# A change to a kernel

A Trainium2 kernel in raw Bass. Each change is traced through the code before it is run; then its result is given, and at the end why.

## The inputs

From the reference program:

~~~python
D_MODEL = 1024
BATCH = 1
SEQ = 512
DEPTH = 1
CHUNK = 64
N_META = 16
PAD = CHUNK - N_META
A_KDIM = 128
A_HEADS = D_MODEL // A_KDIM
A_FDIM = A_HEADS * A_KDIM
A_WIDTH = D_MODEL // 2
A_VDIM = A_WIDTH // A_HEADS
POOL_WINDOWS = (2, 4, 8, 16)
B_GROUPS = 4
B_WIDTH = D_MODEL // 2
B_GDIM = B_WIDTH // B_GROUPS
N_BRANCH = 2
SPLITS = (A_FDIM, 2 * A_FDIM, 2 * A_FDIM + A_WIDTH, 2 * A_FDIM + 2 * A_WIDTH,
          2 * A_FDIM + 2 * A_WIDTH + B_WIDTH, 2 * A_FDIM + 2 * A_WIDTH + B_WIDTH + D_MODEL)
IN_COLS = 2 * A_FDIM + 2 * A_WIDTH + B_WIDTH + N_BRANCH * D_MODEL
D_FF = ((8 * D_MODEL // 3 + 127) // 128) * 128
CONV_W = 3
EPS = 1e-6
DEPTH_2 = 2
HEAD_DIM = 64
N_Q_HEADS = 12
N_KV_HEADS_A = 4
N_MEM_HEADS = 4
N_MEM = 256
MIX_WIDTH = (N_Q_HEADS + N_MEM_HEADS) * HEAD_DIM
W_IN_A = (N_Q_HEADS + 2 * N_KV_HEADS_A + N_MEM_HEADS) * HEAD_DIM
W_IN_B = (3 * N_Q_HEADS + N_MEM_HEADS) * HEAD_DIM
WINDOW = 128
BLOCK = 128
GRID_W = 64
NA_ROWS_MAX = 8
NA_COLS = 16
def setup_inputs(seed=0):
    out = dict(first_inputs(seed))
    for name, value in second_inputs(seed + 1).items():
        if name != "x":
            out[name + "_2"] = value
    return out
def setup_inputs(seed=0):
    import zlib
    import numpy as np
    out = dict(_drawn_inputs(seed))
    spreads = {}
    factors = {'b_f': 8.0,
     'head_norm_g': 2.733,
     'conv_b': 8.0,
     'norm_mix_2': 6.479,
     'norm_ffn_2': 2.726,
     'norm_mem_2': 8.0,
     'norm_final_2': 2.875,
     'sink_a_2': 4.831}
    for name, (base, spread) in spreads.items():
        noise = np.random.default_rng([zlib.crc32(name.encode()), seed]).standard_normal(out[name].shape)
        drawn = base * np.exp(spread * noise) if base else spread * noise
        out[name] = __import__('jax').numpy.asarray(drawn.astype(out[name].dtype))
    for name, factor in factors.items():
        out[name] = (out[name] * factor).astype(out[name].dtype)
    return out
~~~

## The kernel

This version passes the check below. Parts that the changes do not touch are left out, as marked.

~~~python
from contextlib import ExitStack
import concourse.bass as bass
from concourse import mybir
from concourse.alu_op_type import AluOpType as ALU
ACT = mybir.ActivationFunctionType
AX = mybir.AxisListType
F32 = mybir.dt.float32
F32R = mybir.dt.float32r
U8 = mybir.dt.uint8
P = 128
D = 1024
KD = D // P
SEQ = 512
# ... lines 14 to 18 left out
EPS = 1e-6
# ... lines 20 to 24 left out
CHUNKS = SEQ // P
# ... lines 26 to 30 left out
HD = 64
VS = HD + 1
QH = 12
KVA = 4
MH = 4
AH = QH + MH
# ... lines 37 to 42 left out
UNIT = KD * P
def columns():
    at, n = {}, 0
# ... lines 46 to 48 left out
        at[name] = n
# ... lines 50 to 53 left out
    at, n = {}, 0
    for name, width in (("ident", P), ("ones", P), ("eps", 1), ("slopes", QH), ("pair_ones", P), ("restart", T1),
                        ("first_counts", 64)):
        at[name] = n
# ... lines 58 to 60 left out
def build(nc, t):
    pc, cc = columns(), constant_columns()
    ctx = ExitStack()
    with ctx:
# ... lines 65 to 67 left out
        def sb(at, name, shape, dt=F32):
# ... lines 69 to 93 left out
        at = [region]
# ... lines 95 to 102 left out
        at = [first_rows]
# ... lines 104 to 109 left out
        at = [scratch]
        sq = [sb(at, f"sq{i}", [P, T1]) for i in range(2)]
        acc = sb(at, "acc", [P, T1])
# ... lines 113 to 118 left out
        at = [scratch + 5 * 4 * T1]
# ... lines 120 to 122 left out
        at = [region + 2 * HEADS * 4 * T1]
        mix_hi = sb(at, "mix_hi", [P, KD, T1], F32R)
        mix_lo = sb(at, "mix_lo", [P, KD, T1], F32R)
        at = [region]
# ... lines 127 to 137 left out
        at = [k_lo_unused]
# ... lines 139 to 145 left out
        out_rows = sb([ffn_end], "out_rows", [P, CHUNKS, D])
        at = [scratch + 5 * 4 * T1]
# ... lines 148 to 157 left out
        at = [region]
        q_pair = sb(at, "q_pair", [P, AH, SEQ], F32R)
        y_heads = sb([region], "y_heads", [P, AH, SEQ])
# ... lines 161 to 172 left out
        at = [fixed[0] - 2 * 4 * KD * T1]
# ... lines 174 to 181 left out
        at = [scratch]
# ... lines 183 to 199 left out
        ps = [ctx.enter_context(nc.psum_tensor(f"ps{i}", [P, 2, 512], F32)) for i in range(4)]
# ... lines 201 to 210 left out
        ident = con[:, cc["ident"]:cc["ident"] + P]
        ones = con[:, cc["ones"]:cc["ones"] + P]
# ... lines 213 to 265 left out
            def at(self, name, count):
                return self.sems[name], count + self.base[name]
# ... lines 268 to 295 left out
        last = stage("last", "sq", "acc", "z", "turned", "rows", "add", "sum", "root", "inv", "out_dve", "out_pool", "out_act")
# ... lines 297 to 311 left out
        UNITS, WIDTHS = {}, []
# ... lines 313 to 352 left out
        def memory_bank(m, c=0):
            i, b = (2, m % 4) if m % 4 < 2 else ((3, 1)[m // 4], c)
            return ps[i][:, b, 0:NMEM]
# ... lines 356 to 362 stand in the diff
            return x.rearrange("p (h d) -> p h d", d=HD)
        def v_bank(l, half, c):
            if l == 0 or half:
# ... lines 366 to 372 stand in the diff
            i, b = (2, 1) if half else (2 + m % 4 // 2, m % 2)
            return ps[i][:, b, :]
        def last_z(m):
            return (ur, vr)[m % 2]
        def last_scale(c):
            return stat[:, 5, c:c + 1]
# ... lines 379 to 384 left out
        def head_steps(eng, step, first=0):
            for h in range(first, AH + 3):
# ... lines 387 to 414 left out
        def _(sp):
# ... lines 416 to 513 left out
            for c in range(CHUNKS):
                sp.wait_ge(last[("out_dve", "out_pool")[c % 2]], c // 2 + 1)
                sp.wait_ge(last["out_act"], c + 1)
                sp.dma_start(t["out"][0, c * P:(c + 1) * P, :], out_rows[:, c, :]).then_inc(out_sent, 16)
            sp.wait_ge(out_sent, 16 * CHUNKS)
        @block.gpsimd
        def _(pool):
# ... lines 521 to 569 left out
            def low(src, hi, lo, done):
                pool.tensor_tensor(lo, src, hi.bitcast(F32), ALU.subtract).then_inc(done, 1)
# ... lines 572 to 574 left out
            with pool.Fori(0, 4) as i:
                for s in range(2):
                    m = 2 * i + s
                    pool.wait_ge(brs["hi"], m + 1)
                    low(late(zt[s]), late(mix_hi[:, m, :]), late(mix_lo[:, m, :]), brs["lo"])
# ... lines 580 to 588 left out
            for x, heads in ((v_tok, QH), (mv, MH)):
                for c in range(4):
                    pool.memset(x[:, c, :].rearrange("p (h d) -> p h d", h=heads)[:, :, HD:VS], 1.0)\
# ... lines 592 to 617 left out
                    biases(h, h // 3, h % 3)
                ffn_low(ffn2[l], SEQ)
            pool.wait_ge(last["rows"], KD - 1)
# ... lines 621 to 627 stand in the diff
            def split_hi(n, s, width=UNIT):
                act.wait_ge(w_loaded[s], (n - s) * 8 + 16)
                act.wait_ge(used, n + 1)
                act.activation(w_hi[s][:, 0:width], raw[s][:, 0:width], ACT.Copy).then_inc(hi_done, 1)
# ... lines 632 to 634 left out
            act.activation(meta_square[:, :], meta_rows[:, :], ACT.Square, accum_out=stat[0:META, 6, 0:1])\
               .then_inc(n1["sq"], 1)
            def row_squares(c):
                act.wait_ge(x_loaded[c], 16)
                act.activation(z_rows[:, c, :], x_rows[:, c, :], ACT.Square, accum_out=stat[:, 6, c + 1:c + 2])\
                   .then_inc(n1["sq"], 1)
            def row_root(first, count, done):
                act.wait_ge(n1["inv"], done + 1)
# ... lines 643 to 646 left out
            act.activation(H[:, :, 0:META], ps[3][:, 0, 0:KD * META].rearrange("p (k t) -> p k t", k=KD), ACT.Copy)\
# ... lines 648 to 653 left out
            split_hi(0, 0)
            act.wait_ge(n1["inv"], 12)
            act.activation(z_rows[:, 2, 0:D // 2], x_rows[:, 2, 0:D // 2], ACT.Identity, scale=first_scale(3))\
               .then_inc(n1["rows_act"], 1)
            act.wait_ge(n1["meta_z"], 2)
            act.activation(z_hi[:, :, 0:META], z_meta[:, :, :], ACT.Copy).then_inc(n1["hi"], 1)
            act.wait_ge(par_loaded, 16)
            for k in range(KD):
                act.wait_ge(n1["turned"], k + 1)
                act.activation(z_hi[:, k, META:], z_bank(k), ACT.Identity, scale=vec("norm1", k))\
                   .then_inc(n1["hi"], 1)
            split_hi(1, 1)
# ... lines 666 to 674 left out
            def late_scale(s, tokens, into=row_scale):
                act.wait_ge(*s.at("wide", 1))
                act.activation(shaped(tokens, into), psv(tokens, 3), ACT.Copy).then_inc(s["copied"], 1)
# ... lines 678 to 709 left out
            act.activation(V0[:, :], ps[1][0:META, 0, :], ACT.Copy).then_inc(ps_free[1], 1)
            act.activation(V[:, 0:2, :], ps[2][:, :, :], ACT.Copy).then_inc(vs["act"], 1)
            split_hi(n + 5, 1)
            n = UNITS["pinog"]
            with act.Fori(0, 2) as i:
                for s in range(2):
                    split_hi(n + 2 * i + s + 2, s)
                    act.wait_ge(used, n + 2 * i + s + 3)
                    act.activation(two(pin[:, 2 * i + s, PADC:]), out528(s), ACT.Copy).then_inc(ps_free[s], 1)
# ... lines 719 to 740 left out
            def head(h):
# ... lines 742 to 751 left out
                act.activation(two(late(gates[:, h, :])), out516(0), ACT.Copy).then_inc(ps_free[0], 1)
# ... lines 753 to 766 left out
                act.activation(kdt[0:META, 0, :], ps[2][0:META, 1, 0:P], ACT.Copy).then_inc(mx["kdt"], 1)
                act.activation(kdt[:, 1:, :], chunked(ps[2][:, 1, P:], 3), ACT.Copy).then_inc(mx["kdt"], 1)
# ... lines 769 to 771 left out
                if h in (4, 6):
                    act.wait_ge(oas["z"], h // 2 - 1)
                    for g in (h - 4, h - 3):
                        act.activation(late(pin_hi[g]), late(pin[:, g, PADC:]), ACT.Copy).then_inc(oas["hi"], 1)
                act.wait_ge(used, n + 2 * h + 4)
                act.activation(two(late(gates[:, HEADS + h, :])), out516(1), ACT.Copy).then_inc(ps_free[1], 1)
                if h + 1 < HEADS:
                    split_hi(n + 2 * h + 3, 1)
            def taken(p):
                act.wait_ge(mx["o"], 2 * p + 3)
                act.activation(qf[:, 4 * p, META:], ps[3][:, 0, :], ACT.Copy).then_inc(mx["o_read"], 1)
                act.activation(qf[:, 4 * p, QLO:META], ps[3][:, 1, 96:96 + META - QLO], ACT.Copy).then_inc(mx["o_read"], 1)
            def squared(p):
                act.wait_ge(mx["o_read"], 2 * p + 3)
                act.activation(late(qf[:, 4 * p + 1, :]), late(qf[:, 4 * p, :]), ACT.Square).then_inc(oas["sq"], 1)
            def inverse(p, i):
# ... lines 788 to 791 left out
                act.activation(late(qf[:, 4 * p + 2, :]), late(qf[:, 4 * p + 2, :]), ACT.Exp, scale=-0.5).then_inc(oas["inv"], 1)
# ... lines 793 to 795 left out
            for p in range(3):
                act.wait_ge(oas["z"], p + 1)
                act.activation(late(z_hi[:, p, :]), late(qf[:, 4 * p, :]), ACT.Copy).then_inc(oas["hi"], 1)
# ... lines 799 to 803 left out
            act.activation(late(z_hi[:, 3, :]), late(qf[:, 12, :]), ACT.Copy).then_inc(oas["hi"], 1)
            n = UNITS["branch"]
            for i in range(4):
                for s in range(2):
# ... lines 808 to 813 left out
                    act.activation(late(mix_hi[:, m, :]), late(zt[s]), ACT.Copy).then_inc(brs["hi"], 1)
            def residual_squares(name, tokens, sems, g=None, g2=None, order=None):
                n, freed = UNITS[name], FREED[name]
                def one(m, s, width):
                    if sems:
                        act.wait_ge(ps_free[s], freed[s] + 2 + m // 2)
                        hi, x, square = z_tile(z_hi, m, tokens), h_tile(tokens, m), sq[s][:, 0:tokens]
                        if order:
# ... lines 822 to 824 left out
                            for to, blocks in turned_blocks(z):
                                done = act.activation(to, x[:, blocks], ACT.Identity, scale=g(m))
                            done.then_inc(sems["z"], 1)
                            act.wait_ge(*sems.at("z", m + 1))
                            act.activation(hi, z, ACT.Copy).then_inc(sems["z_hi"], 1)
                            for to, blocks in turned_blocks(square):
                                done = act.activation(to, x[:, blocks], ACT.Square)
                            done.then_inc(sems["sq"], 1)
                        else:
                            if g:
                                act.activation(hi, x, ACT.Identity, scale=g(m)).then_inc(sems["z_hi"], 1)
                            act.activation(square, x, ACT.Square).then_inc(sems["sq"], 1)
                        if g2:
                            act.activation((ur, vr)[s][:, 0:tokens], x, ACT.Square, scale=g2(m))\
                               .then_inc(sems["sq"], 1)
# ... lines 840 to 865 left out
            def merged_squares():
                n, freed, sums = UNITS["down_b"], FREED["down_b"], norm_a0
                for u, (kind, m) in enumerate(MERGED):
                    act.wait_ge(used, n + u + 3)
                    split_hi(n + u + 2, (n + u) % 2, WIDTHS[n + u + 2])
                    if kind == "down":
# ... lines 872 to 876 left out
                        if m >= 2:
                            act.wait_ge(*sums.at("acc", 2 * m))
                        act.activation(sq[i][:, 0:SEQ], x, ACT.Square).then_inc(sums["sq"], 1)
                        act.activation((ur, vr)[i][:, 0:SEQ], x, ACT.Square, scale=vec("final_g", m))\
                           .then_inc(sums["sq"], 1)
                    elif m % 4 < 2:
                        head = MH * (m // 4) + 2 * (m % 4)
                        for i in range(2):
                            for j in range(2):
                                x = act.activation(mk_raw[j * HD:(j + 1) * HD, head + i, :],
                                                   memory_bank(m)[i * HD:(i + 1) * HD, :], ACT.Copy)
# ... lines 888 to 893 left out
            def last_squares():
                n, freed = UNITS["down1_b"], FREED["down1_b"]
                def rows(m):
                    act.wait_ge(last["turned"], m + 1)
                    act.activation(out_rows[:, :, m * P:(m + 1) * P],
                                   last_bank(m).rearrange("p (c f) -> p c f", c=CHUNKS), ACT.Copy)\
                       .then_inc(last["rows"], 1)
                act.preload_act_table_set("sqrt_and_others")
                for m in range(KD - 1):
                    s = m % 2
                    act.wait_ge(ps_free[s], freed[s] + 2 + m // 2)
                    if m >= 2:
                        act.wait_ge(last["acc"], m)
                    act.activation(sq[s][:, 0:SEQ], H[:, m, META:], ACT.Square).then_inc(last["sq"], 1)
                    if m >= 2:
                        act.wait_ge(last["turned"], m - 1)
                    act.activation(last_z(m)[:, 0:SEQ], H[:, m, META:], ACT.Identity, scale=vec("out_g", m))\
                       .then_inc(last["z"], 1)
                    if m < 6:
                        split_hi(n + m + 2, s, SLOT)
# ... lines 914 to 916 left out
                for half in range(2):
                    lo = half * HALF_SEQ
                    act.wait_ge(last["add"], half + 1)
                    act.activation(sq[1][:, lo:lo + HALF_SEQ], H[:, KD - 1, META + lo:META + lo + HALF_SEQ],
                                   ACT.Square).then_inc(last["sq"], 1)
                    act.wait_ge(last["inv"], 6 * half + 1)
                    act.activation(stat[:, 1, 2 * half:2 * half + 2], stat[:, 0, 2 * half:2 * half + 2], ACT.Sqrt)\
                       .then_inc(last["root"], 1)
                    act.wait_ge(last["turned"], KD + half)
# ... lines 926 to 931 stand in the diff
                for b, half in enumerate("ab"):
                    name = f"up{tag}_{half}"
                    n = UNITS[name]
                    if b and before:
                        before()
                    def body(j, width, first=False):
# ... lines 938 to 940 left out
                        split_hi(n + 2 * j + 2, 0, width)
# ... lines 942 to 949 left out
                        split_hi(n + 2 * j + 3, 1, width)
                        act.wait_ge(*s.at("g", jj + 1))
                        act.activation(g_hi[:, j, 0:tokens], gv[:, 0:tokens], ACT.Copy).then_inc(s["hi"], 1)
# ... lines 953 to 969 left out
            def layer(l):
                n, freed = UNITS[f"qk{l}"], FREED[f"qk{l}"]
                queries, keys, s = 6, (2, 6)[l], atts[l]
                def rounded_heads(m):
# ... lines 974 to 979 left out
                    if l and (m < queries or m >= queries + keys):
                        for to, of in TURNED:
                            done = act.activation(hi[:, :, to], tile[:, :, of], ACT.Copy)
                    else:
                        done = act.activation(hi, tile, ACT.Copy)
                    done.then_inc(s["q_hi"], 1)
                for m in range(queries + keys + 2):
# ... lines 987 to 991 left out
                    split_hi(n + m + 2, half, WIDTHS[n + m + 2])
                    if m == 0 and l == 1:
                        late_scale(norm_a[l], SEQ, att_scale)
                    elif m == 0:
                        act.wait_ge(*norm_a0.at("wide", 2))
                        act.activation(att_scale[:, 0:SEQ], ps[3][:, 1, :], ACT.Copy).then_inc(norm_a0["copied"], 1)
# ... lines 998 to 1000 left out
                    for j in range(2):
                        heads = ps[half][j * HD:(j + 1) * HD, 0:1, :]
                        if queries <= m < queries + keys:
                            for rows in (slice(0, HD), slice(HD, P)):
                                x = act.activation(scaled_heads[half][rows, j:j + 1, :], heads, ACT.Copy)
                        else:
                            x = act.activation(scaled_heads[half][0:HD, j:j + 1, :], heads, ACT.Copy, scale=HD ** -0.5)
                    x.then_inc(ps_free[half], 1)
                    if m == 3:
                        act.wait_ge(mem_keys, 4)
                        act.activation(mk_hi[:, :, :], mk_raw[:, MH * l:MH * l + MH, :], ACT.Copy).then_inc(s["mk_hi"], 1)
                rounded_heads(queries + keys + 1)
                n = UNITS[f"v{l}"]
                def values_taken(half, count, width):
                    act.wait_ge(used, n + count * (half + 1) + 2)
                    for c in range(2):
                        x = act.activation(values_of(v_tok[:, c, :], half * width // HD, width // HD),
                                           by_head(v_bank(l, half, c)[:, 0:width]), ACT.Identity, scale=token_scale(l, c))
# ... lines 1019 to 1024 left out
                           .then_inc(s["exp"], 1)
                def copy(h, memory, b):
                    _, width = span(memory, b, l)
# ... lines 1028 to 1040 stand in the diff
                            act.activation(sink_exp[(r + 2) % 3][:, :], neg_max[(r + 2) % 3][:, :], ACT.Exp,
                                           bias=vec("sink", h - 1))
                        exps(h - 1, (r + 2) % 3, memory, (0,))
# ... lines 1044 to 1049 stand in the diff
                    count, width = ((2, KVA * HD), (4, 384))[l]
                    final = half == (0, 1)[l]
                    for i in range(count):
                        m = count * half + i
                        if i == count - 1:
                            if final:
                                step(1, 1, 1, 0)
                            values_taken(half, count, width)
# ... lines 1058 to 1066 stand in the diff
                else:
                    ffn("1", SEQ, ffn2[1], None, norm_f1)
            layer(0)
            layer(1)
        @block.vector
        def _(dve):
            def split_lo(n, s, width=UNIT):
                dve.wait_ge(hi_done, n + 1)
                dve.tensor_tensor(w_lo[s][:, 0:width], raw[s][:, 0:width], w_hi[s][:, 0:width].bitcast(F32),
                                  ALU.subtract).then_inc(lo_done, 1)
# ... lines 1077 to 1084 left out
            def row_inverse(first, count, done, squared):
                v, root, y, yy, f, better = (stat[:, i, first:first + count] for i in range(6))
                dve.wait_ge(n1["sq"], squared)
                dve.tensor_scalar(v, stat[:, 6, first:first + count], 1.0 / D, EPS, ALU.mult, ALU.add)\
                   .then_inc(n1["inv"], 1)
                dve.wait_ge(n1["root"], 1 + done // 6)
                dve.reciprocal(y, root).then_inc(n1["inv"], 1)
                dve.wait_ge(n1["inv"], done + 2)
                dve.tensor_tensor(yy, y, y, ALU.mult).then_inc(n1["inv"], 1)
                dve.wait_ge(n1["inv"], done + 3)
                dve.tensor_tensor(f, yy, v, ALU.mult).then_inc(n1["inv"], 1)
                dve.wait_ge(n1["inv"], done + 4)
                dve.tensor_scalar(f, f, -0.5, 1.5, ALU.mult, ALU.add).then_inc(n1["inv"], 1)
                dve.wait_ge(n1["inv"], done + 5)
                dve.tensor_tensor(better, y, f, ALU.mult).then_inc(n1["inv"], 1)
# ... lines 1100 to 1133 left out
            dve.tensor_tensor(lbc[:, 0, :], lb0, lbc[:, 2, :], ALU.subtract).then_inc(lb_step, 1)
            dve.tensor_tensor(lbc[:, 1, :], lb1, lbc[:, 2, :], ALU.subtract).then_inc(lb_step, 1)
            def norm_inverse(s, tokens):
# ... lines 1137 to 1139 left out
                dve.tensor_scalar(v, ps[2][0:width, 0, 0:n], 1.0 / D, EPS, ALU.mult, ALU.add).then_inc(s["inv"], 1)
# ... lines 1141 to 1143 left out
                dve.tensor_tensor(yy, y, y, ALU.mult).then_inc(s["inv"], 1)
                dve.wait_ge(*s.at("inv", 3))
                dve.tensor_tensor(f, yy, v, ALU.mult).then_inc(s["inv"], 1)
                dve.wait_ge(*s.at("inv", 4))
                dve.tensor_scalar(f, f, -0.5, 1.5, ALU.mult, ALU.add).then_inc(s["inv"], 1)
                dve.wait_ge(*s.at("inv", 5))
                dve.tensor_tensor(better, y, f, ALU.mult).then_inc(s["inv"], 1)
# ... lines 1151 to 1156 left out
            def late_inverse(s, tokens, row=0, done=1, roots=1):
# ... lines 1158 to 1161 left out
                dve.wait_ge(*s.at("inv", done + 1))
                dve.tensor_tensor(yy, y, y, ALU.mult).then_inc(s["inv"], 1)
                dve.wait_ge(*s.at("inv", done + 2))
                dve.tensor_tensor(f, yy, v, ALU.mult).then_inc(s["inv"], 1)
                dve.wait_ge(*s.at("inv", done + 3))
                dve.tensor_scalar(f, f, -0.5, 1.5, ALU.mult, ALU.add).then_inc(s["inv"], 1)
                dve.wait_ge(*s.at("inv", done + 4))
                dve.tensor_tensor(better, y, f, ALU.mult).then_inc(s["inv"], 1)
# ... lines 1170 to 1186 left out
            def less_decay(h):
                dve.wait_ge(mx["scan"], h + 2)
                dve.wait_ge(mx["log_k"], h + 1)
                dve.tensor_tensor(B[:, :], B[:, :], A[:, :], ALU.subtract).then_inc(mx["less"], 1)
# ... lines 1191 to 1210 left out
            dve.tensor_copy(exchange, ident[:, ::-1]).then_inc(vs["exchange"], 1)
# ... lines 1212 to 1265 left out
            def head(h):
# ... lines 1267 to 1291 left out
                if h in (5, 7):
                    for g in (h - 5, h - 4):
                        dve.wait_ge(oas["hi"], g + 1)
                        dve.tensor_tensor(late(pin_lo[g]), late(pin[:, g, PADC:]), late(pin_hi[g]).bitcast(F32),
                                          ALU.subtract).then_inc(oas["pin_lo"], 1)
# ... lines 1297 to 1378 left out
            def residual(name, tokens, sems, g=None, twice=False, order_in=None, order_out=None):
                n, freed = UNITS[name], FREED[name]
                if sems:
                    dve.memset(acc[:, 0:tokens], 0.0).then_inc(sems["acc"], 1)
                    if twice:
                        dve.memset(sig[:, 0:tokens], 0.0).then_inc(sems["acc"], 1)
# ... lines 1385 to 1392 left out
                def square(sums, x, done):
                    dve.wait_ge(*sems.at("sq", done + 1))
                    dve.wait_ge(*sems.at("acc", done + 1 + twice))
                    dve.tensor_tensor(sums[:, 0:tokens], sums[:, 0:tokens], x[:, 0:tokens], ALU.add)\
                       .then_inc(sems["acc"], 1)
# ... lines 1398 to 1431 left out
            def memory_split():
                for k in range(KD):
                    dve.wait_ge(mem_hi, k + 1)
                    dve.scalar_tensor_tensor(mz_lo[:, k, :], turned_memory(k), vec("mem_g", k),
                                             mz_hi[:, k, :].bitcast(F32), ALU.mult, ALU.subtract).then_inc(mem_lo, 1)
            def merged_residual():
# ... lines 1438 to 1442 left out
                    dve.tensor_tensor(stat[:, 11, 0:4], stat[:, 5, 0:4], stat[:, 5, 0:4], ALU.mult).then_inc(s["inv"], 1)
# ... lines 1444 to 1454 left out
                dve.memset(acc[:, 0:SEQ], 0.0).then_inc(s["acc"], 1)
                dve.memset(sig[:, 0:SEQ], 0.0).then_inc(s["acc"], 1)
                for u, (kind, m) in enumerate(MERGED):
# ... lines 1458 to 1462 left out
                    if kind == "down":
                        dve.wait_ge(*s.at("z_hi", m + 1))
                        dve.wait_ge(ps_free[i], freed[i] + 2 + m // 2)
                        dve.scalar_tensor_tensor(z_lo[:, m, 0:SEQ], h_tile(SEQ, m), lbc[:, 4, m:m + 1],
                                                 z_hi[:, m, 0:SEQ].bitcast(F32), ALU.mult, ALU.subtract)\
                           .then_inc(s["z_lo"], 1)
                        for j, (total, x) in enumerate(((acc, sq[i]), (sig, (ur, vr)[i]))):
                            dve.wait_ge(*s.at("sq", 2 * m + j + 1))
                            dve.wait_ge(*s.at("acc", 2 * m + j + 1))
                            dve.tensor_tensor(total[:, 0:SEQ], total[:, 0:SEQ], x[:, 0:SEQ], ALU.add)\
                               .then_inc(s["acc"], 1)
# ... lines 1474 to 1483 left out
            def last_residual():
                n = UNITS["down1_b"]
                dve.memset(acc[:, 0:SEQ], 0.0).then_inc(last["acc"], 1)
                for m in range(KD - 1):
# ... lines 1488 to 1490 left out
                    dve.wait_ge(last["sq"], m + 1)
                    dve.wait_ge(last["acc"], m + 1)
                    dve.tensor_tensor(acc[:, 0:SEQ], acc[:, 0:SEQ], sq[s][:, 0:SEQ], ALU.add).then_inc(last["acc"], 1)
                    if m < 6:
                        split_lo(n + m + 2, s, SLOT)
                for half in range(2):
# ... lines 1497 to 1499 left out
                    dve.tensor_tensor(tile, tile, ps[1][:, half, 0:HALF_SEQ], ALU.add).then_inc(last["add"], 1)
                    dve.wait_ge(last["add"], half + 1)
                    dve.wait_ge(last["turned"], KD - 2)
                    dve.tensor_scalar(last_z(KD - 1)[:, lo:lo + HALF_SEQ], tile, vec("out_g", KD - 1), 1.0,
                                      ALU.mult, ALU.mult).then_inc(last["z"], 1)
# ... lines 1505 to 1511 stand in the diff
                    dve.tensor_tensor(yy, y, y, ALU.mult).then_inc(last["inv"], 1)
                    dve.wait_ge(last["inv"], done + 3)
                    dve.tensor_tensor(f, yy, v, ALU.mult).then_inc(last["inv"], 1)
                    dve.wait_ge(last["inv"], done + 4)
                    dve.tensor_scalar(f, f, -0.5, 1.5, ALU.mult, ALU.add).then_inc(last["inv"], 1)
                    dve.wait_ge(last["inv"], done + 5)
                    dve.tensor_tensor(better, y, f, ALU.mult).then_inc(last["inv"], 1)
                    dve.wait_ge(last["inv"], done + 6)
                    dve.wait_ge(last["rows"], KD - 1)
                    dve.tensor_scalar(out_rows[:, c, 0:DONE], out_rows[:, c, 0:DONE], last_scale(c), 1.0,
                                      ALU.mult, ALU.mult).then_inc(last["out_dve"], 1)
            def ffn(tag, tokens, s, norm, own, before=None, between=None, **scales):
                for b, half in enumerate("ab"):
# ... lines 1525 to 1528 left out
                    def body(j, width, first=False):
# ... lines 1530 to 1533 left out
                        split_lo(n + 2 * j + 2, 0, width)
# ... lines 1535 to 1569 left out
                    if b == 0:
# ... lines 1571 to 1574 left out
                        if tag == "":
                            dve.wait_ge(*s.at("hi", FH))
                            dve.tensor_tensor(g_lo[:, FH - 1, 0:tokens], gv[:, 0:tokens],
                                              g_hi[:, FH - 1, 0:tokens].bitcast(F32), ALU.subtract).then_inc(s["lo"], 1)
# ... lines 1579 to 1592 left out
            def layer(l):
# ... lines 1594 to 1603 left out
                def rest_heads(m):
# ... lines 1605 to 1612 left out
                    if l and (m < first_key or m >= first_key + keys):
                        for to, of in TURNED:
                            done = dve.tensor_tensor(lo[:, :, to], tile[:, :, of], hi[:, :, to].bitcast(F32), ALU.subtract)
                    else:
                        done = dve.tensor_tensor(lo, tile, hi.bitcast(F32), ALU.subtract)
                    done.then_inc(s["q_lo"], 1)
# ... lines 1619 to 1622 left out
                for m in range(2 * pairs):
# ... lines 1624 to 1634 left out
                    if m == 4:
                        dve.wait_ge(*s.at("mk_hi", 1))
                        dve.tensor_tensor(mk_lo[:, :, :], mk_raw[:, MH * l:MH * l + MH, :], mk_hi[:, :, :].bitcast(F32),
                                          ALU.subtract).then_inc(s["mk_lo"], 1)
# ... lines 1639 to 1660 left out
                def largest(h, r, b):
                    def pairs_of(x):
                        return x.rearrange("p (j k) -> p j k", j=2)
                    dve.tensor_tensor_reduce(pairs_of(ls(r, b)[:, 0:NMEM]), pairs_of(banks(r + b)[:, 0:NMEM]),
                                             ones.rearrange("p (o k) -> p o k", o=1).to_broadcast([P, 2, P]),
# ... lines 1666 to 1679 left out
                def front_blocks(h, blocks):
                    dve.wait_ge(*s.at("bias", h + 1))
                    dve.wait_ge(*s.at("q_lo", 2 * pairs))
                    for b in blocks:
                        scored(h, b)
                        biased(h, h, b)
# ... lines 1686 to 1697 stand in the diff
                        if banded:
                            dve.wait_ge(*s.at("bias", h + 1))
                        scored(h, 0)
# ... lines 1701 to 1703 left out
                    if done:
                        y = chunked(y_bank(r), 4)
                        sums, total = y[:, :, HD:VS], row_sum[r][:, :].rearrange("p (c o) -> p c o", o=1)
                        factor = rsum[r][:, :].rearrange("p (c o) -> p c o", o=1)
                        dve.wait_ge(*s.at("y", 4 * h - 8))
                        if l == 0 and n_ - 3 < QH:
# ... lines 1710 to 1718 left out
                    if front:
                        summed(h, r, 1)
                        scored(h, 2)
# ... lines 1722 to 1729 stand in the diff
                        if banded:
                            negated(h, r)
# ... lines 1732 to 1734 left out
                for half in range((1, 2)[l]):
                    count, width = ((2, KVA * HD), (4, 384))[l]
                    final = half == (0, 1)[l]
                    for i in range(count):
# ... lines 1739 to 1747 left out
                        elif i == count - 1:
                            values_taken(half, count, width)
# ... lines 1750 to 1759 stand in the diff
                else:
                    ffn("1", SEQ, ffn2[1], None, norm_f1)
# ... lines 1762 to 1764 left out
        def _(pe):
# ... lines 1766 to 1783 left out
            def gemm(name, tokens, count, hi, lo, kt=KD, tile_ready=None, outs_of=None, after_unit=None, in_unit=None,
                     wide=0):
                n, freed = UNITS[name], FREED[name]
                def pair(i, tile_ready, outs_of=outs_of):
                    for s in range(2):
                        pe.wait_ge(ps_free[s], freed[s] + 1 + i)
                        if outs_of:
                            outs = outs_of(s)
                        else:
                            outs = outs528(s) if tokens == T1 else [(ps[s][:, 0, 0:tokens], 0, tokens)]
                        if tile_ready:
                            pe.wait_ge(lo_done, n + 2 * i + s + 3)
                            for k in range(kt):
                                if s == 0:
                                    tile_ready(k)
                                x = products(s, k, 0, hi[:, k, :], lo[:, k, :], outs, k == 0, k == kt - 1)
                                if in_unit and s == 1 and k == 3:
                                    in_unit()
                        else:
                            pe.wait_ge(hi_done, n + 2 * i + s + 1)
                            for k in range(kt):
                                rounded(s, k, 0, hi[:, k, :], lo[:, k, :], outs, k == 0)
                            pe.wait_ge(lo_done, n + 2 * i + s + 3)
                            for k in range(kt):
                                x = rest(s, k, 0, hi[:, k, :], outs, k == kt - 1)
                        x.then_inc(used, 1)
                        if after_unit and tile_ready and s == 0:
                            after_unit()
                if tile_ready:
                    pair(0, tile_ready, None if wide else outs_of)
                    for i in range(1, wide):
                        pair(i, None, None)
                    first = max(wide, 1)
                    with pe.Fori(0, count - first) as i:
                        pair(i + first, None)
                else:
                    with pe.Fori(0, count) as i:
                        pair(i, None)
# ... lines 1822 to 1847 left out
            for k in range(6):
# ... lines 1849 to 1855 left out
                z_turn(k, 3).then_inc(n1["turned"], 1)
            def first_tile(k):
                pe.wait_ge(n1["lo"], k + 2)
                if k in (1, 2):
                    for c in range(CHUNKS):
                        x = z_turn(k + 5, c)
                    x.then_inc(n1["turned"], 1)
            def norm_sum(s, tokens):
                n, width = pieces(tokens)
                pe.wait_ge(*s.at("acc", KD + 1))
# ... lines 1866 to 1869 left out
            def norm_spread(s, tokens, row=5, done=6, bank=0):
                n, width = pieces(tokens)
                pe.wait_ge(*s.at("inv", done))
# ... lines 1873 to 1978 left out
            def pair_sum(p, i):
                pe.wait_ge(oas["sq"], p + 1)
# ... lines 1981 to 2063 left out
            gemm("out", CONV, 4, mix_hi, mix_lo, KD, lambda k: pe.wait_ge(brs["lo"], k + 3), outs516)
            def ffn(tag, tokens, s, norm, between=None):
                normed = SEQ if tag else CONV
                for b, half in enumerate("ab"):
                    if b:
                        gemm(f"up{tag}_{half}", tokens, FH, z_hi, z_lo, KD, None, None if tag else conv_outs)
                    else:
                        gemm(f"up{tag}_{half}", tokens, FH, z_hi, z_lo, KD, late_tile(norm),
# ... lines 2072 to 2079 left out
                    else:
                        gemm(f"down{tag}_{half}", tokens, 4, g_hi, g_lo, FH,
                             lambda k: pe.wait_ge(*s.at("lo", 2 + b * FH + k)))
            def last_gemm(tile_ready):
                n, freed = UNITS["down1_b"], FREED["down1_b"]
                def turn(m, half=0, chunks=CHUNKS):
# ... lines 2086 to 2088 left out
                    for i in range(chunks):
                        lo = half * HALF_SEQ + i * P
                        x = pe.transpose(last_bank(m, half)[:, i * P:(i + 1) * P], last_z(m)[:, lo:lo + P], ident)
# ... lines 2092 to 2101 stand in the diff
                    s = m % 2
                    outs = [(ps[s][:, 0, :], 0, SEQ)]
                    pe.wait_ge(ps_free[s], freed[s] + 1 + m // 2)
# ... lines 2105 to 2135 left out
            def merged_gemm(tile_ready):
# ... lines 2137 to 2165 left out
                def values(u, m):
# ... lines 2167 to 2170 left out
                    for kk_ in range(4):
# ... lines 2172 to 2177 left out
                        if (m, kk_) == (6, 1):
                            pe.wait_ge(*norm_a0.at("acc", 2 * KD + 2))
# ... lines 2180 to 2203 left out
            def layer(l):
# ... lines 2205 to 2217 left out
                def scores(h, r, n_, b, kv):
# ... lines 2219 to 2230 left out
                    pe.matmul(bank, q_pair[:, n_, b * P:(b + 1) * P], rest_, start=False, stop=True).then_inc(s["s"], 1)
# ... lines 2232 to 2266 left out
                def turn(h, r, memory, b):
# ... lines 2268 to 2271 left out
                    for j in range(width // P):
                        x = pe.transpose(ps[3][:, b % 2, j * P:(j + 1) * P],
                                         ls(r, b)[:, lo + j * P:lo + (j + 1) * P], ident)
                    x.then_inc(s["t"], 1)
                def values(h, r, memory, b, kv, n_):
# ... lines 2277 to 2280 left out
                    for j in range(width // P):
                        block = key_block(memory, b, j, l)
                        if memory:
                            v = mv[:, 2 * l + block, (n_ - QH) * VS:(n_ - QH + 1) * VS]
                        else:
                            v = v_tok[:, block, kv * VS:(kv + 1) * VS]
# ... lines 2287 to 2292 stand in the diff
                    rb, memory = (r + 1) % 3, n_ - 2 >= QH
                    if n_ == 2:
                        pe.wait_ge(*s.at("vd", (1, 2)[l]))
                    for b in range(4):
# ... lines 2297 to 2300 left out
                        if front:
                            scores(h, r, n_, b, kv)
                        if b == 0 and n_ >= 3:
                            values(h - 3, r, n_ - 3 >= QH, 3, last_kv, n_ - 3)
                        elif b and back:
# ... lines 2306 to 2324 stand in the diff
def constants():
    import numpy as np
    cc = constant_columns()
    c = np.zeros((P, cc["all"]), np.float32)
    c[:, cc["ident"]:cc["ident"] + P] = np.eye(P)
    c[:, cc["ones"]:cc["ones"] + P] = 1
    c[:, cc["pair_ones"]:cc["pair_ones"] + P] = np.kron(np.eye(2), np.ones((VD, VD)))
    restart = np.ones(T1)
# ... lines 2333 to 2336 left out
    c[:, cc["eps"]] = EPS
# ... lines 2338 to 2408 left out
~~~

## The check

Each version is built for the chip and then run in the instruction-level simulator with its race detector on. The run must end, and the outputs must be finite and agree with the reference within bounds. A version can fail by a data race, a semaphore race, a deadlock, NaN or inf, wrong values, a read of memory that it has not written, or a refusal by the build. The simulator fills memory that was never written with NaN and refuses most reads of bytes that still belong to an earlier tile. The race detector takes semaphore waits and drains, with what follows from them, as order. Queue order serves between TensorE's matmuls and transposes, except in the row-tile case below; on another engine it does not order a compute instruction's write after an earlier compute instruction's read, whatever the distance. It also counts as data races, when nothing orders them, two engines on one PSUM bank and 32-partition quadrant, reads included; two matmuls from different row tiles of one tiling mode into one bank and quadrant; and two Pool instructions in which different Q7 cores both read or both write the same 16 partitions, the cores being counted from each operand's start partition. A wait on an engine's compute instruction covers its earlier compute instructions. Most reads of SBUF or PSUM bytes last written under another tensor's name are refused, padding included.

## Change 1, to the kernel above

~~~diff
--- before.py
+++ after.py
@@ -356,7 +356,7 @@
         def y_slot(head):
             return chunked(y_heads[:, head // 2 * 2, :], 4)[:, :, head % 2 * HD:(head % 2 + 1) * HD]
         def y_bank(r):
-            return (ps[0][:, 0, :], ps[0][:, 1, :], ps[1][:, 0, :])[r][:, 0:4 * VS]
+            return (ps[1][:, 0, :], ps[0][:, 1, :], ps[0][:, 0, :])[r][:, 0:4 * VS]
         def values_of(x, h0, heads):
             return x[:, h0 * VS:(h0 + heads) * VS].rearrange("p (h d) -> p h d", h=heads)[:, :, 0:HD]
         def by_head(x):
@@ -366,7 +366,7 @@
                 return ps[(0, 3)[c // 2]][:, c % 2, :]
             return ((ps[2], 0), (ps[2], 1), (ps[1], 1), (ps[1], 0))[c][0][:, (0, 1, 1, 0)[c], :]
         def turn_bank(k):
-            i, b = ((2, 0), (2, 1), (3, 0), (3, 1), (0, 1), (1, 1), (1, 0), (2, 0))[k]
+            i, b = ((1, 1), (2, 0), (2, 1), (0, 1), (3, 0), (3, 1), (1, 1), (2, 0))[k]
             return ps[i][:, b, :]
         HALF_SEQ, DONE = SEQ // 2, (KD - 1) * P
         def last_bank(m, half=0):
@@ -621,7 +621,8 @@
             for half in range(2):
                 c = 2 * half + 1
                 pool.wait_ge(last["inv"], 6 * half + 6)
-                pool.tensor_scalar(out_rows[:, c, 0:DONE], out_rows[:, c, 0:DONE], last_scale(c), 1.0,
+                done = (DONE, 4 * P)[half]
+                pool.tensor_scalar(out_rows[:, c, 0:done], out_rows[:, c, 0:done], last_scale(c), 1.0,
                                    ALU.mult, ALU.mult).then_inc(last["out_pool"], 1)
         @block.scalar
         def _(act):
@@ -926,6 +927,9 @@
                     act.wait_ge(last["inv"], 6 * half + 6)
                     for i in range(2):
                         c = 2 * half + i
+                        if c == 3:
+                            act.activation(out_rows[:, c, 4 * P:DONE], out_rows[:, c, 4 * P:DONE], ACT.Identity,
+                                           scale=last_scale(c))
                         act.activation(out_rows[:, c, DONE:], last_bank(KD - 1, half)[:, i * P:(i + 1) * P],
                                        ACT.Identity, scale=last_scale(c)).then_inc(last["out_act"], 1)
             def ffn(tag, tokens, s, norm, own, before=None, between=None, **scales):
@@ -1028,13 +1032,16 @@
                     act.wait_ge(*s.at("t", 4 * h + (b + 1)))
                     act.wait_ge(*s.at("y", 4 * h + (b - 1)))
                     act.activation(pts[b % 2][:, 0:width], ps[3][:, b % 2, 0:width], ACT.Copy).then_inc(s["pa"], 1)
+                def turned_hi(k):
+                    act.wait_ge(*s.at("turned", k + 1))
+                    act.activation(mix_hi[:, k, 0:SEQ], turn_bank(k), ACT.Copy).then_inc(s["hi"], 1)
                 def step(h, r, n_, g):
                     mid, back = 1 <= n_ <= AH, 2 <= n_ < AH + 2
                     memory = n_ - 1 >= QH
-                    if n_ == AH + 1:
-                        split_hi(UNITS[f"out{l}"] + 1, 1)
                     if back:
                         copy(h - 2, n_ - 2 >= QH, 0)
+                    if n_ == AH + 1:
+                        turned_hi(0)
                     if mid:
                         act.wait_ge(*s.at("neg", h))
                         if l == 0 and not memory:
@@ -1044,6 +1051,8 @@
                     for b in (1, 2):
                         if back:
                             copy(h - 2, n_ - 2 >= QH, b)
+                        if n_ == AH + 1:
+                            turned_hi(b)
                         if mid:
                             exps(h - 1, (r + 2) % 3, memory, ((1,), (2, 3))[b - 1])
                 for half in range((1, 2)[l]):
@@ -1058,9 +1067,9 @@
                         if not final or i < count - 1:
                             split_hi(n + m + 2, i % 2, WIDTHS[n + m + 2])
                 head_steps(act, step, 2)
-                for k in range(KD):
-                    act.wait_ge(*s.at("turned", k + 1))
-                    act.activation(mix_hi[:, k, 0:SEQ], turn_bank(k), ACT.Copy).then_inc(s["hi"], 1)
+                split_hi(UNITS[f"out{l}"] + 1, 1)
+                for k in range(3, KD):
+                    turned_hi(k)
                 residual_squares(f"out{l}", SEQ, norm_f[l], lambda k: vec("ffn_g", KD * l + k))
                 if l == 0:
                     ffn("0", SEQ, ffn2[0], norm_a1, norm_f0, g=lambda k: vec("mix_g", KD + k), order=1)
@@ -1505,7 +1514,7 @@
                     v, root, y, yy, f, better = (stat[:, i, c:c + 2] for i in range(6))
                     done = 6 * half
                     dve.wait_ge(last["sum"], half + 1)
-                    dve.tensor_scalar(v, ps[0][:, 1, c:c + 2], 1.0 / D, EPS, ALU.mult, ALU.add).then_inc(last["inv"], 1)
+                    dve.tensor_scalar(v.rearrange("p (b o) -> p b o", o=1), ps[0][:, :, half:half + 1], 1.0 / D, EPS, ALU.mult, ALU.add).then_inc(last["inv"], 1)
                     dve.wait_ge(last["root"], half + 1)
                     dve.reciprocal(y, root).then_inc(last["inv"], 1)
                     dve.wait_ge(last["inv"], done + 2)
@@ -1686,12 +1695,14 @@
                     if 3 in blocks:
                         dve.wait_ge(*s.at("ls", 4 * h + 4))
                         negated(h, h)
+                def turned_lo(k):
+                    dve.wait_ge(*s.at("hi", k + 1))
+                    dve.tensor_tensor(mix_lo[:, k, 0:SEQ], turn_bank(k), mix_hi[:, k, 0:SEQ].bitcast(F32),
+                                      ALU.subtract).then_inc(s["lo"], 1)
                 def step(h, r, n_, g):
                     banded, front, back, done = n_ < QH, n_ < AH, 2 <= n_ < AH + 2, n_ >= 3
                     back_memory = n_ - 2 >= QH
                     rb = (r + 1) % 3
-                    if n_ == AH + 1:
-                        split_lo(UNITS[f"out{l}"] + 1, 1)
                     summed = biased if banded else largest
                     if front:
                         dve.wait_ge(*s.at("t", 4 * h - 8))
@@ -1722,8 +1733,13 @@
                         dve.memset(carrier[:, :], 0.0)
                         summed(h, r, 2)
                         scored(h, 3)
+                    if n_ == AH + 1:
+                        turned_lo(0)
                     if back:
                         copy(h - 2, back_memory, 3)
+                    if n_ == AH + 1:
+                        turned_lo(1)
+                        turned_lo(2)
                     if front:
                         summed(h, r, 3)
                         dve.wait_ge(*s.at("ls", 4 * h + 4))
@@ -1750,10 +1766,9 @@
                         if not final or i < count - 1:
                             split_lo(n + m + 2, i % 2, WIDTHS[n + m + 2])
                 head_steps(dve, step, 2)
-                for k in range(KD):
-                    dve.wait_ge(*s.at("hi", k + 1))
-                    dve.tensor_tensor(mix_lo[:, k, 0:SEQ], turn_bank(k), mix_hi[:, k, 0:SEQ].bitcast(F32),
-                                      ALU.subtract).then_inc(s["lo"], 1)
+                for k in range(3, KD):
+                    turned_lo(k)
+                split_lo(UNITS[f"out{l}"] + 1, 1)
                 residual(f"out{l}", SEQ, norm_f[l], lambda k: vec("ffn_g", KD * l + k), order_in=l)
                 if l == 0:
                     ffn("0", SEQ, ffn2[0], norm_a1, norm_f0, g=lambda k: vec("mix_g", KD + k), order_out=1)
@@ -2092,10 +2107,14 @@
                     x.then_inc(last["turned"], 1)
                 def sums(half):
                     pe.wait_ge(last["acc"], KD)
-                    pe.wait_ge(last["sq"], KD + half)
-                    for c in range(2 * half, 2 * half + 2):
-                        for x, a in ((acc, True), (sq[1], False)):
-                            y = pe.matmul(ps[0][:, 1, c:c + 1], x[:, c * P:(c + 1) * P], ones[:, 0:1],
+                    if half:
+                        pe.wait_ge(last["inv"], 1)
+                    for x, a in ((acc, True), (sq[1], False)):
+                        if not a:
+                            pe.wait_ge(last["sq"], KD + half)
+                        for i in range(2):
+                            c = 2 * half + i
+                            y = pe.matmul(ps[0][:, i, half:half + 1], x[:, c * P:(c + 1) * P], ones[:, 0:1],
                                           start=a, stop=not a)
                     y.then_inc(last["sum"], 1)
                 for m in range(KD - 1):
@@ -2287,6 +2306,14 @@
                         x = pe.matmul(y_bank(r)[:, b * VS:(b + 1) * VS], pts[b % 2][:, j * P:(j + 1) * P], v,
                                       start=j == 0, stop=j == width // P - 1)
                     x.then_inc(s["y"], 1)
+                def y_turn(k):
+                    pe.wait_ge(*s.at("out", 2 * k + 2))
+                    if k >= 6:
+                        pe.wait_ge(*s.at("lo", k - 5))
+                    for c in range(4):
+                        x = pe.transpose(turn_bank(k)[:, c * P:(c + 1) * P],
+                                         y_heads[:, 2 * k, c * P:(c + 1) * P], ident)
+                    x.then_inc(s["turned"], 1)
                 def step(h, r, n_, g):
                     front, back = n_ < AH, 2 <= n_ < AH + 2
                     kv, back_kv, last_kv = (h, h - 2, h - 3) if l else (g, g - 1 if r < 2 else g, g - 1)
@@ -2306,19 +2333,20 @@
                             if (n_, b) == (2, 1):
                                 pe.wait_ge(*s.at("va", (1, 2)[l]))
                             values(h - 2, rb, memory, b - 1, back_kv, n_ - 2)
+                        if n_ == AH + 1:
+                            y_turn(b)
                 pe.wait_ge(*s.at("q_lo", (10, 14)[l]))
                 pe.wait_ge(*s.at("mk_lo", 1))
                 pe.wait_ge(ones_set, 8)
                 head_steps(pe, step, 2)
-                pe.wait_ge(*s.at("out", AH))
-                for k in range(KD):
-                    if k == 7:
-                        pe.wait_ge(*s.at("lo", 1))
-                    for c in range(4):
-                        x = pe.transpose(turn_bank(k)[:, c * P:(c + 1) * P],
-                                         y_heads[:, 2 * k, c * P:(c + 1) * P], ident)
-                    x.then_inc(s["turned"], 1)
-                gemm(f"out{l}", SEQ, 4, mix_hi, mix_lo, KD, lambda k: pe.wait_ge(*s.at("lo", k + 1)))
+                for k in (4, 5, 6):
+                    y_turn(k)
+                pe.wait_ge(*s.at("out", AH - 1))
+                def out_tile(k):
+                    if k == 5:
+                        y_turn(7)
+                    pe.wait_ge(*s.at("lo", k + 1))
+                gemm(f"out{l}", SEQ, 4, mix_hi, mix_lo, KD, out_tile)
                 ffn(str(l), SEQ, ffn2[l], norm_f[l])
             layer(0)
             layer(1)
~~~

### Trace

1. The hunks in order.
- `y_bank`: swaps the banks of r=0 and r=2. r=0 is now ps[1]/0, r=1 ps[0]/1, r=2 ps[0]/0.
- `turn_bank`: new order (1,1),(2,0),(2,1),(0,1),(3,0),(3,1),(1,1),(2,0).
- Pool: `out_rows` chunk 3 is scaled over 0:512 only.
- ACT: scales `out_rows[:, 3, 512:896]` before the chunk's `out_act` instruction.
- ACT `layer`: `turned_hi(0..2)` move into step 17; `split_hi(out+1)` moves after `head_steps`; `turned_hi(3..7)` follow.
- DVE last norm: reads `ps[0][:, :, half:half+1]`.
- DVE `layer`: `turned_lo(0..2)` in step 17, 3..7 later, `split_lo(out+1)` last.
- PE `sums`: banks 0 and 1 of ps[0], column `half`, plus a wait on `inv`.
- PE `layer`: `y_turn(0..3)` in step 17, 4..6 after, 7 inside `out_tile`; the `out` wait falls from 16 to 15.

2. Which head is in which bank at the end? AH = 16, so the last steps are h = 16, 17, 18. Head 13 (r=1) is in ps[0]/1, head 14 (r=2) in ps[0]/0, head 15 (r=0) in ps[1]/0. Writer and reader both call `y_bank`, so the swap is consistent.

3. Does the swap disturb the start of the pipeline? Head 0 now writes ps[1]/0, an output bank of the qk units. Before `head_steps`, PE waits `q_lo` 10 or 14; that split follows ACT's rounding, which follows the copies out of ps[half]. For l=1, half 0 of v also left c=3 in ps[1]/0; `pe.wait_ge(*s.at("vd", (1, 2)[l]))` and the `va` wait stand before the first `values`. Head 2 reaches ps[0]/0 later still, after the same waits. These lines order the accesses.

4. PE step 17, b=0: `values(14, …, 3)`, then `y_turn(0)` into (1,1). Could a score read still be open in (1,1), (2,0) or (2,1)? `values(14, 3)` consumes the DVE copy of step 16. That copy comes after DVE's step 15, where `summed(h,r,3)` was the last score read. Its own wait line is left out, but the operand `pts` forces such a wait; a wait on DVE covers its earlier instructions. The same copy follows DVE's `done` block of step 16, which reads head 13 in ps[0]/1. So `y_turn(3)` into (0,1) is also covered, although its own wait is only `out` 8.

5. `y_turn(4)` and `y_turn(5)` write ps[3], where `copy` reads. ACT's copy(15,2) of (3,0) precedes `values(15,2)` in step 17; DVE's copy(15,3) of (3,1) precedes `values(15,3)` in step 18. Both transposes come after step 18 on PE.

6. Reused banks: k=6 shares (1,1) with k=0 and waits `lo` 6-5=1. k=7 shares (2,0) with k=1 and waits `lo` 2. `turned_lo(k)` waits `hi` k+1, so ACT's read is included. The increments of `turned` run in order 0 to 7.

7. Does step 17 deadlock? ACT copy(15,0) needs `y` 59 and `t` 61; PE supplies these by b=0. `turned_hi(0)` needs `turned` 1, also b=0. copy(15,1) needs `y` 60, from b=0, and turned_hi(1) `turned` 2, from b=1. The b=2 pair is alike. DVE's `done` needs `y` 60, from b=0; `turned_lo(0)` needs `hi` 1; copy(15,3) needs PE's b=3; then turned_lo(1), (2). Nothing PE waits on in b=1..3 lies behind DVE's later instructions. Step 18 takes `values(15,3)` from copy(15,3), and DVE's `done` takes `y` 64. Then y_turn(6) needs out 14 and lo 1, both already behind.

8. The out GEMM. Unit s=0 writes ps[0]/0, which held head 14; `out` 15 covers heads 0 to 14. At k=5, `y_turn(7)` waits `out` 16, so head 15 has been read from ps[1]/0 before unit s=1 starts. `tile_ready` runs only for s=0 of pair 0, hence once. Tile k waits `lo` k+1; `lo` 6 depends on `turned` 6, supplied before the GEMM, and `lo` 8 on y_turn(7). The transposes go to (2,0), away from the open accumulation in ps[0]/0.

9. Could the moved split starve PE? Unit s=0 waits `lo_done` n+3, unit s=1 n+4; elsewhere `split_hi(n+2)` is paired with `used` n+3, so the counts carry a start of 2 and s=0 needs split n only. `split_lo(n+1)` follows turned_lo(7), which needs only the s=0 unit. No cycle, and split order stays monotone.

10. New earlier writes: `mix_hi[:, 0..2]` and `mix_lo[:, 0..2]` now land while head 15 still uses `ls` and `pts`. `q_pair` takes 16*512*4 = 32768 bytes from `region`; `mix_hi` starts at 2*8*4*528 = 33792, past it and past `y_heads`. The places of `ls`, `pts` and `v_tok` are in left-out lines, so overlap cannot be decided here.

11. `sums`: the two open groups are in different banks, so `start` in one cannot clear the other's bits; the Trainium skill's PSUM page limits the clearing to one bank. For half 1, `start` keeps column 0's data, and PE waits `inv` 1, DVE's read of both banks. Bank ps[0]/0 held unit m=6; `acc` 8 follows its squares, which follow its residual add. Transposes use ps[2] and ps[3] by `last_bank`. `sq` 8 and 9 are awaited before `sq[1]` is read. No cycle: `inv` 1 needs only `sum` 1.

12. DVE's operands: `v` viewed as [128,2,1] against ps[0][:, :, half:half+1], also [128,2,1], one PSUM input. Column i is chunk 2*half+i, matching `stat[:, i, c:c+2]`. Legal and right.

13. ACT's read of its own `out_rows` for c=3: is it ordered after `rows`? ACT waits `inv` 12. DVE waits `rows` 7 in half 0 before scaling, hence before `inv` 7 to 12. Ordered by semaphores. Pool's 0:512 is disjoint from 512:896. SP's `out_act` 4 covers the earlier ACT instruction, and `out_pool` 2 the Pool part.

14. No fault follows from the printed lines. The riskiest new access is the step-17 writing of turned banks and `mix` rows. The banks are closed by `values(14,3)` depending on DVE's step-16 copy, and ps[1]/0 by `y_turn(7)`'s wait on `out` 16; the `mix` layout remains the unseen risk. The forecast is a pass.

Verdict before the run: it passes the check (chance of passing: 70 in 100).

### Result

The version passed the check. It also gave the right result on a Trainium2 chip.

## Why change 1 passed

A near version failed with a data race:

~~~text
PsumBankConflict: PSUM bank conflict (core 0): PE WRITE(ps0) and the earlier DVE READ(ps0) both use PSUM bank 0, partitions 0-31, and nothing orders them: the earlier instruction is DVE instruction #1858 and engine PE is only synchronized with DVE instructions through #1857.
Prior Instruction I-6638 : DVE TensorScalarPtr wait:S[last_sum]>=1 out=[dt.float32@stat_53_set:[[78, 128], [1, 2]]] in=[dt.float32@ps0_set:[[1024, 128], [512, 2]], 0.0009765625, 0.000001] op0=AluOpType.mult reverse0=False op1=AluOpType.add reverse1=False apply_transpose=False is_tensor_scalar_addr=False is_scalar_tensor_tensor=False is_tensor_tensor_scan=False negate_second_output=False  update:S[last_inv]++1
[cut]
~~~

From that version to this one:

~~~diff
--- before.py
+++ after.py
@@ -2108,4 +2108,6 @@
                 def sums(half):
                     pe.wait_ge(last["acc"], KD)
+                    if half:
+                        pe.wait_ge(last["inv"], 1)
                     for x, a in ((acc, True), (sq[1], False)):
                         if not a:
~~~

The easiest place to break was `sums(1)`. Its matmuls write banks 0 and 1 of ps[0], on the partitions where DVE's half-0 instruction reads `ps[0][:, :, half:half+1]`. Different columns do not help: the Trainium skill's PSUM page and the check both count a collision by bank and 32-partition quadrant.

The old kernel waited `pe.wait_ge(last["sq"], KD + half)` before any matmul. For half 1 that is 9, and ACT reaches its ninth square only after `act.wait_ge(last["inv"], 6 * half + 6)` of half 0, so DVE's read was already behind. This change moves that wait behind the two `acc` matmuls, and `acc` 8 holds before half 0, so it no longer orders them. `if half: pe.wait_ge(last["inv"], 1)` restores the order, since `inv` 1 is the increment of that very read.

The near version lacks only those two lines. Its message names a PE write of ps0 bank 0 against DVE #1858, I-6638, which waits `S[last_sum]>=1` and increments `last_inv`, with PE synchronized only through #1857. That is the half-0 read, one instruction past PE's knowledge. The PE instruction is not printed; it is likely the half-1 `acc` matmul into bank 0. The wait adds no cycle, because `inv` 1 needs only `sum` 1.

The trace in hindsight. The forecast was right. Step 11 decided it: it names "PE waits `inv` 1, DVE's read of both banks", the wait missing from the near version, though it does not say that the old `sq` 9 wait had given this order. Step 4 infers the wait behind `pts` from left-out lines, step 9 infers the start of `lo_done` from the pairing with `used`, and step 10 leaves the places of `ls`, `pts` and `v_tok` undecided. The simulator's pass settles these three for that checker, and the chip run gave the right result.

To carry over. When a wait is moved behind some of the instructions it stood before, list what it ordered indirectly, here DVE's read of a PSUM bank before the next half's matmul writes it, and find the line that now orders those instructions.
